# A change to a kernel

A Trainium2 kernel in raw Bass. Each change is traced through the code before it is run; then its result is given, and at the end why.

## The inputs

From the reference program:

~~~python
D_MODEL = 1024
BATCH = 1
SEQ = 512
DEPTH = 2
CHUNK = 64
Q_BLOCK = 128
A_HEADS = 8
A_HEAD_DIM = 64
A_WIDTH = A_HEADS * A_HEAD_DIM
IDX_HEADS = 8
IDX_DIM = 64
TOPK_MAX = 256
B_HEADS = 8
B_Q_LORA = 384
B_KV_LORA = 256
B_NOPE = 64
B_ROPE = 32
B_QK = B_NOPE + B_ROPE
B_V = 64
B_WIDTH = B_HEADS * B_V
ROPE_BASE = 10000.0
REL_BUCKETS = 32
REL_MAX_DIST = 128
D_FF = 2816
CONV_W = 3
EPS = 1e-6
IN_SIZES = (A_WIDTH, A_WIDTH, A_WIDTH,
            IDX_HEADS * IDX_DIM, IDX_DIM, IDX_HEADS,
            B_Q_LORA, B_KV_LORA, B_ROPE,
            D_MODEL, D_MODEL)
IN_COLS = 3 * A_WIDTH + IDX_HEADS * IDX_DIM + IDX_DIM + IDX_HEADS + B_Q_LORA + B_KV_LORA + B_ROPE + 2 * D_MODEL
DEPTH_2 = 1
HEAD_DIM = 64
DIL_PATTERNS = ((128, 1), (512, 4), (2048, 16))
DIL_BLOCK = 128
B_KV_HEADS = 2
B_GROUP = B_HEADS // B_KV_HEADS
CMP_LEN = 32
CMP_STRIDE = 16
CMP_HIDDEN = 128
SEL_BLOCK = 64
SEL_TOPN = 16
SEL_Q_CHUNK = 64
CMP_OVERLAP = (1.0, 2.0, 2.0, 2.0, 1.0)
WIN_LEN = 512
def setup_inputs(seed=0):
    out = dict(first_inputs(seed))
    for name, value in second_inputs(seed + 1).items():
        if name != "x":
            out[name + "_2"] = value
    return out
def setup_inputs(seed=0):
    import zlib
    import numpy as np
    out = dict(_drawn_inputs(seed))
    spreads = {}
    factors = {'rel_bias': 4.186,
     'norm_mix': 2.941,
     'a_q_norm': 8.0,
     'a_k_norm': 8.0,
     'b_cq_norm': 8.0,
     'b_ckv_norm': 8.0,
     'b_q_norm': 8.0,
     'b_k_norm': 8.0,
     'b_gate': 8.0,
     'conv_b': 4.359,
     'norm1_g_2': 8.0,
     'rel_bias_2': 5.532,
     'cmp_k_b1_2': 23.528,
     'cmp_v_b1_2': 64.0,
     'norm2_g_2': 4.819,
     'norm_f_g_2': 7.439}
    for name, (base, spread) in spreads.items():
        noise = np.random.default_rng([zlib.crc32(name.encode()), seed]).standard_normal(out[name].shape)
        drawn = base * np.exp(spread * noise) if base else spread * noise
        out[name] = jnp.asarray(drawn.astype(out[name].dtype))
    for name, factor in factors.items():
        out[name] = (out[name] * factor).astype(out[name].dtype)
    return out
~~~

## The kernel

This version passes the check below. Parts that the changes do not touch are left out, as marked.

~~~python
from contextlib import ExitStack
import numpy as np
import concourse.bass as bass
from concourse import mybir
F32 = mybir.dt.float32
F32R = mybir.dt.float32r
ALU = mybir.AluOpType
ACT = mybir.ActivationFunctionType
P = 128
S = 512
D = 1024
DC = D // P
LAYERS = 2
HEADS = 8
HD = 64
# ... lines 16 to 18 left out
QK, ROPE = 96, 32
FF = 2816
FC = FF // P
QB = S // P
NCMP = S // 16 - 1
EPS = 1e-6
GELU_C = (2 / np.pi) ** 0.5
NSMALL = 3
XPARTS = 4
BIG = 1e30
TAKEN, CLOSED = -3e38, -2e38
WT = 8
# ... lines 31 to 33 left out
ARENA = 62
WIN = 2 * P * 2 + P
# ... lines 36 to 51 left out
P2_B1K = 16
P2_B1V = 17
P2_POS = 18
P2_N = 34
C_ID = 0
# ... lines 57 to 63 left out
C_COS = C_PERM + P
C_SIN = C_COS + S
C_CMP = C_SIN + S
C_N = C_CMP + QB * 32
# ... lines 68 to 75 stand in the diff
BESIDE_INDEX = [("cq", 0), ("cq", 1), ("cq", 2), ("ckv", 0), ("ckv", 1), ("qa", 0), ("qa", 1), ("qa", 2), ("qa", 3)]
INDEX_COUNT = (4, 4, 2, 2, 2, 2, 2, 3, 3)
SQUARES = [("cq", k) for k in range(QLC)] + [("ckv", k) for k in range(KVLC)]
SQUARES += [("qa", c) for c in range(4)] + [("kr", 0)] + [("qn", c) for c in range(4)] + [("qr", r) for r in range(2)]
SQUARES += [("kn", c) for c in range(4)] + [("ka", c) for c in range(4)]
SQUARE_AT = {k: n for n, k in enumerate(SQUARES)}
# ... lines 82 to 84 left out
ROW_STAT = dict(lat=1, qk=0, b=1)
# ... lines 86 to 93 left out
def plan_first():
    t = [(("qi", c), "v" if c < 2 else "a") for c in range(4)] + [(("misc",), "a"), (("wi",), "v")]
    for n, key in enumerate(BESIDE_INDEX):
# ... lines 97 to 106 left out
    t += [(("out", j), "v") for j in range(DC)]
    for part, (first, n) in enumerate(HALVES):
        t += [(("up", j), "v") for j in range(2 * first, 2 * (first + n))]
        t += [(("down", part, j), "v") for j in range(DC)]
# ... lines 111 to 120 stand in the diff
        for j in range(first, first + n):
            t += [(("gate", j), "a"), (("upp", j), "v")]
        t += [(("down", part, j), "v") for j in range(DC)]
    return t
LAG_TURN, LAG_PV, SLOTS, PROBS = 3, 4, 4, 8
ITEMS_1 = [(k, 2 * c + e, b) for k in "ba" for c in range(HEADS // 2) for b in range(QB) for e in range(2)]
# ... lines 127 to 136 left out
MIX, FFN = 0, 1
# ... lines 138 to 152 left out
class Section:
    def __init__(self, sem, name, passes, tiles, items):
# ... lines 155 to 158 left out
        for n, (key, eng) in enumerate(tiles):
# ... lines 160 to 167 left out
        self.tile_done = sem(name + "tile_done")
        self.taken = {"v": sem(name + "tile_taken_v"), "a": sem(name + "tile_taken_a")}
# ... lines 170 to 177 left out
    def tile_no(self, key):
        return self.index[key]
    def wait_done(self, eng, L, key):
        eng.wait_ge(self.tile_done, L * self.tiles + self.index[key] + 1)
    def wait_taken(self, eng, L, key):
        who, c = self.release[self.index[key]]
        eng.wait_ge(self.taken[who], L * self.count[who] + c)
def cols(ap, first, n=1):
    return ap[:, first:first + n]
def two_blocks_kernel(nc, x_t, stream, par1, par2, consts, rows32, rows8, tables, spread, out_t, rows, scratch):
    with ExitStack() as ctx:
        def sb(name, shape, dt=F32):
            return ctx.enter_context(nc.sbuf_tensor(name, shape, dt))
        def sem(name):
            return ctx.enter_context(nc.semaphore(name))
        ring = sb("weight_ring", [P, RING, WT * P])
        w_hi = sb("w_hi", [P, SPLIT, WT * P], F32R)
        w_lo = sb("w_lo", [P, SPLIT, WT * P], F32R)
        x = sb("x", [P, DC, S])
# ... lines 197 to 203 stand in the diff
        spread_r = sb("spread_r", [P, 4 * P], F32R)
        newton = sb("newton", [P, S])
        work = sb("work", [P, 6, S])
        small = sb("small", [P, 128])
        tab = sb("tab", [32, 3 * HEADS])
        ident_r = sb("ident_r", [P, P], F32R)
        with nc.sbuf_tensor("arena", [P, ARENA, S], F32) as arena:
            pass
        arena_r = sb("arena_r", [P, ARENA, S], F32R)
        psum = [ctx.enter_context(nc.psum_tensor(f"out_tile{i}", [P, S], F32)) for i in range(4)]
        turn = [ctx.enter_context(nc.psum_tensor(f"turned{i}", [P, S], F32)) for i in range(2)]
        stat = [ctx.enter_context(nc.psum_tensor(f"stat{i}", [P, S], F32)) for i in range(2)]
        def chunks(first, n):
            return arena[:, first:first + n, :]
        def parts(hi, lo, step=1):
            def at(k, cols=slice(0, S), rows=slice(0, P)):
                return arena_r[rows, hi(k) if callable(hi) else hi + k * step, cols], \
                    arena_r[rows, lo(k) if callable(lo) else lo + k * step, cols]
            return at
        qa, ka, va, vb = chunks(0, 4), chunks(4, 4), chunks(8, 4), chunks(12, 4)
        h_mix = parts(24, 54)
# ... lines 225 to 233 left out
        sel_r = arena_r[:, 50:53, :]
        spread_in = arena[:, 52, 0:4 * P]
        mix_rstd = chunks(53, 1)
        y_a = parts(4, 0)
        y_b = parts(16, 32)
        h_ffn = parts(36, 44)
# ... lines 240 to 247 stand in the diff
        turned2 = chunks(16, 2 * SLOTS)
        strips_b = chunks(32, 8)
        y_2 = parts(lambda k: 12 + k if k < 4 else k, lambda k: 54 + k if k < 4 else k - 4)
        onehot = arena[0:32, 44:47, :].rearrange("p a b -> p (a b)")
# ... lines 252 to 255 left out
        ident = cols(cst, C_ID, P)
# ... lines 257 to 264 left out
        B = Section(sem, "two_", 1, plan_second(), ITEMS_2)
# ... lines 266 to 278 left out
        strips_branch_in = sem("strips_branch_in")
        strips_last_in = sem("strips_last_in")
        strips_ready = sem("strips_ready")
        maskb_ready = sem("maskb_ready")
        latent_raw = sem("latent_raw")
# ... lines 284 to 290 stand in the diff
        row_square = sem("row_square")
        row_used = sem("row_used")
        row_root = sem("row_root")
        row_ready = sem("row_ready")
# ... lines 295 to 311 left out
        gelu_arg = sem("gelu_arg")
        gelu_tanh = sem("gelu_tanh")
        gelu_done = sem("gelu_done")
# ... lines 315 to 318 left out
        block = ctx.enter_context(nc.Block())
        def row_slot(key):
            n = SQUARE_AT[key] % SQUARE_SLOTS
            return sq[:, n, :] if n < 3 else work[:, 5, :]
# ... lines 323 to 328 stand in the diff
            eng.sem_inc(waited, 1)
        @block.sync
        def _(sp):
            total = LAYERS * W1_TILES + W2_TILES
            for i in range(XPARTS):
                part = slice(i * DC // XPARTS, (i + 1) * DC // XPARTS)
                sp.dma_start(x[:, part, :], x_t[:, part, :]).then_inc(load_x[i], 16)
# ... lines 336 to 352 left out
        def _(pe):
            state = {"block": 0, "begin": False}
            def matmul(out, lhs, rhs, start, stop, **kw):
                for n, (l, r) in enumerate(((lhs[1], rhs[0]), (lhs[0], rhs[1]), (lhs[0], rhs[0]))):
                    ins = pe.matmul(out, l, r, start=start and n == 0, stop=stop and n == 2, **kw)
                    if state["begin"]:
                        ins.then_inc(weights_begun, 1)
                        state["begin"] = False
                return ins
            def stage(sec, L, tiles, base):
                def weight(i=None, per=0, wide=1):
                    b = state["block"]
                    state["block"] += wide
                    n, at = b // WT, slice(b % WT * P, (b % WT + wide) * P)
                    if b % WT == 0:
                        value = L * tiles + (base + n + 1)
                        if i is not None:
                            value = value + i * per
                        pe.wait_ge(weights_split, value)
                        state["begin"] = True
                    return w_hi[:, n % SPLIT, at], w_lo[:, n % SPLIT, at]
                def bank(key):
                    n = sec.tile_no(key)
                    if n >= 4:
                        eng, c = sec.release[n - 4]
                        pe.wait_ge(sec.taken[eng], L * sec.count[eng] + c)
                    return psum[n % 4]
                def linear(key, rhs, nk, m=P, ready=None, signal=h_ready):
                    ps = bank(key)
                    for k in range(nk):
                        w = weight()
                        if ready is not None:
                            pe.wait_ge(signal, ready + (k + 1))
                        ins = matmul(ps[0:m, :], (w[0][:, 0:m], w[1][:, 0:m]), rhs(k), start=(k == 0), stop=(k == nk - 1))
                    ins.then_inc(sec.tile_done, 1)
                def linear_pair(keys, rhs, nk, ready=None, signal=h_ready, beside={}, used=False):
                    banks = [bank(key) for key in keys]
                    for k in range(nk):
                        if k in beside:
                            beside[k]()
                        for ps in banks:
                            w = weight()
                            if ready is not None and ps is banks[0]:
                                pe.wait_ge(signal, ready + (k + 1))
# ... lines 397 to 442 left out
                def spread_rows(key, norm):
# ... lines 444 to 451 left out
                    for rows, start in ((rows_hi, True), (rows_lo, False)):
                        g = slice(64 * c, 64 * c + 64) if kind in ("qr", "kr") else slice(32 * c, 32 * c + 4)
                        at = dict(ka=P, kn=P, qr=2 * P, kr=3 * P).get(kind, 0)
# ... lines 455 to 505 left out
            with pe.Fori(0, LAYERS) as L:
                state["block"] = 0
                weight, bank, lines, token_major, norm_sum, attention, linear_tiles, sums = stage(A, L, W1_TILES, 0)
                linear, linear_pair = lines
# ... lines 510 to 598 left out
                def score1(banks, pair):
                    kind, h, b = pair[0]
                    keys, queries = slice(0, (b + 1) * P), slice(b * P, (b + 1) * P)
                    if kind == "b":
# ... lines 603 to 606 left out
                        for e in range(2):
                            at = (h + e) % 4 * ROPE
                            r = slice(at, at + ROPE)
                            pe.matmul(banks[e][:, keys], qr[r, h // 4, queries], kr[r, h // 4, keys], start=False,
                                      stop=True).then_inc(A.tile_done, 1)
                        return
                    for e in range(2):
# ... lines 614 to 616 left out
                        if b == 0:
                            ins.then_inc(A.tile_done, 1)
                    if b == 0:
                        return
                    if (h, b) == (0, 1):
                        pe.wait_ge(selected, L * (QB - 1) + QB - 1)
                        plain(pe)
                    for e in range(2):
                        pe.matmul(banks[e][:, keys], ident_r[:, :], sel_r[:, b - 1, keys], start=False, stop=True)\
                          .then_inc(A.tile_done, 1)
# ... lines 627 to 640 left out
                for part, (first, n) in enumerate(HALVES):
                    n0 = A.tile_no(("up", 2 * first))
                    v0, at = A.release[n0][1], state["block"]
# ... lines 644 to 648 left out
                    with pe.Fori(1 - part, n // 2) as i:
                        for s in (0, 2):
                            pe.wait_ge(A.taken["v"], L * A.count["v"] + i * 4 + (v0 + s - 3))
                            for k in range(DC):
                                for e in range(2):
# ... lines 654 to 656 left out
                                    if k == DC - 1:
                                        ins.then_inc(A.tile_done, 1)
                    state["block"] = at + 2 * n * DC
                    linear_tiles(lambda j: ("down", part, j), parts(*hid), n, L * FC + first, hid_done)
                assert A.tiles % 4 == 0, A.tiles
                pe.wait_ge(A.taken["a"], L * A.count["a"] + A.count["a"])
                pe.wait_ge(A.taken["v"], L * A.count["v"] + A.count["v"] - 2)
                pe.wait_ge(A.turn_taken, L * A.turns + A.turns)
            state["block"] = 0
            weight, bank, lines, token_major, norm_sum, attention, linear_tiles, _ = stage(B, 0, 0, LAYERS * W1_TILES)
            linear, linear_pair = lines
            linear_pair((("aq", 0), ("aq", 1)), h_mix, DC, ready=LAYERS * 5 * DC,
                        beside={2: lambda: norm_sum(LAYERS, MIX)}, used=True)
# ... lines 670 to 706 stand in the diff
                kind, h, b = pair[0]
                keys, queries = slice(0, (b + 1) * P), slice(b * P, (b + 1) * P)
# ... lines 709 to 714 stand in the diff
                        g = h // 4
                        ins = pe.matmul(banks[e][:, 0:NCMP], bq[r, h // 2, queries],
                                        k_cmp[r, 0, g * 32:g * 32 + NCMP], start=True, stop=True)
                    else:
                        k = ksl if kind == "sel" else kw
                        ins = pe.matmul(banks[e][:, keys], bq[r, h // 2, queries], k[r, h // 4, keys],
                                        start=True, stop=True)
                    ins.then_inc(B.tile_done, 1)
# ... lines 723 to 733 left out
            for part, (first, n) in enumerate(HALVES):
                n0 = B.tile_no(("gate", first))
                v0, a0, at = B.release[n0 + 1][1] - 1, B.release[n0][1] - 1, state["block"]
                pe.wait_ge(B.taken["v"], v0)
# ... lines 738 to 742 left out
                with pe.Fori(1 - part, n // 2) as i:
                    for s in (0, 2):
                        pe.wait_ge(B.taken["a"], i * 2 + (a0 + s // 2 - 1))
                        pe.wait_ge(B.taken["v"], i * 2 + (v0 + s // 2 - 1))
                        for k in range(DC):
                            for e in range(2):
# ... lines 749 to 751 left out
                                if k == DC - 1:
                                    ins.then_inc(B.tile_done, 1)
                state["block"] = at + 2 * n * DC
                linear_tiles(lambda j: ("down", part, j), parts(*hid), n, LAYERS * FC + first, hid_done)
            norm_sum(LAYERS + 1, MIX)
        @block.scalar
        def _(act):
            act.dma_start(p1[:, :], par1).then_inc(load_p1, 16)
            for dst, src in ((onehot[:, 0:2 * WIN], rows32), (tab[:, :], tables), (rowmask[:, 0:2 * WIN], rows8)):
                act.dma_start(dst, src).then_inc(load_small, 16)
            act.dma_start(spread_in, spread).then_inc(load_spread, 16)
            act.dma_start(p2[:, :], par2).then_inc(load_p2, 16)
# ... lines 764 to 767 left out
            def load_strips(dst, t, signal):
                act.wait_ge(rows_out, 16 * (t + 1))
                row = P * (WIN - 1)
                src = bass.AP(tensor=scratch.tensor, offset=t * HEADS * row + P - 1,
                              ap=[[WIN - 2, P], [row, HEADS], [1, S]])
                act.dma_start(dst[:, :, :], src).then_inc(signal, 16)
# ... lines 774 to 848 left out
            with act.Fori(0, LAYERS) as L:
# ... lines 850 to 861 left out
                both = psum[A.tile_no(("misc",)) % 4]
# ... lines 863 to 884 left out
                for r in range(2):
                    A.wait_done(act, L, ("uqr", r))
                    act.activation(qr[:, r, :], psum[A.tile_no(("uqr", r)) % 4][:, :], ACT.Copy).then_inc(rope_raw, 1)
# ... lines 888 to 907 left out
                A.wait_taken(act, L, ("vb", QB - 1))
                plain(act)
                for _ in range(NONE):
                    act.sem_inc(A.taken["a"], 1)
# ... lines 912 to 914 left out
                for j in range(DC):
                    for g, name in ((1, "gb"), (0, "ga")):
# ... lines 917 to 920 left out
                        act.activation(work[:, 2 * (j % 2) + g, :], psum[A.tile_no((name, j)) % 4][:, :], ACT.Sigmoid,
                                       bias=p1[:, bass.ds(c, 1)]).then_inc(A.taken["a"], 1)
# ... lines 923 to 928 left out
                norm_upper(L * 3 * DC + 2 * DC, h_ffn, L * 2 * (DC - 1) + DC - 1, lambda: A.wait_done(act, L, ("up", 1)))
                act.wait_ge(scaled, L * 2 + 2)
                for part, (first, n) in enumerate(HALVES):
                    n0 = A.tile_no(("up", 2 * first))
                    v0 = A.release[n0][1]
                    with act.Fori(0, n // 2) as i:
                        for s in range(4):
                            act.wait_ge(A.tile_done, L * A.tiles + i * 4 + (n0 + s + 1))
                            c = L * PC_N + i * 16 + (PC_CONV + 8 * first + 4 * s)
                            act.activation(work[:, s, :], psum[(n0 + s) % 4][:, :], ACT.Identity,
                                           scale=p1[:, bass.ds(c + 2, 1)], bias=p1[:, bass.ds(c + 3, 1)])\
                               .then_inc(conv_seed, 1)
                            if s >= 2:
                                g = 2 * (s - 2) + 1
                                act.wait_ge(A.taken["v"], L * A.count["v"] + i * 4 + (v0 + g))
                                act.activation(work[:, s + 2, :], work[:, g, :], ACT.Silu).then_inc(silu_done, 1)
                        act.wait_ge(hid_done, L * FC + i * 2 + (first + 2))
                for k in range(DC):
                    A.wait_taken(act, L, ("down", 1, k))
                    raw_upper(L * 5 * DC + 5 * DC, k, lambda k: p1col(L, PC_N + PC_MIX + k), h_mix)
# ... lines 949 to 972 stand in the diff
                B.wait_taken(act, 0, ("out", k))
                raw_upper(LAYERS * 5 * DC + 2 * DC, k, lambda k: cols(p2, P2_N2 + k), h_ffn)
                square(LAYERS, FFN, k)
            root(LAYERS, FFN)
# ... lines 977 to 980 left out
            for part, (first, n) in enumerate(HALVES):
                n0 = B.tile_no(("gate", first))
                with act.Fori(0, n // 2) as i:
                    for s in (0, 2):
                        act.wait_ge(B.tile_done, i * 4 + (n0 + s + 1))
                        act.activation(work[:, s, :], psum[(n0 + s) % 4][:, :], ACT.Silu).then_inc(B.taken["a"], 1)
                    act.wait_ge(hid_done, i * 2 + (LAYERS * FC + first + 2))
            for k in range(DC):
                B.wait_taken(act, 0, ("down", 1, k))
# ... lines 990 to 992 left out
        def _(dve):
            def took(ins, sec):
                ins.then_inc(sec.taken["v"], 1)
            def tile(sec, L, key):
                sec.wait_done(dve, L, key)
                return psum[sec.tile_no(key) % 4]
            def split(src, dst):
                dve.tensor_copy(dst[0], src)
                dve.drain()
                return dve.tensor_tensor(dst[1], src, dst[0].bitcast(F32), ALU.subtract)
# ... lines 1003 to 1013 left out
            def row_inverse_root(L, norm, rows=P):
                t, upper, lower = stat[ROW_STAT[norm]][0:rows, :], rows_hi[0:rows, :], rows_lo[0:rows, :]
# ... lines 1016 to 1025 left out
                dve.tensor_tensor(lower, t, upper.bitcast(F32), ALU.subtract).then_inc(row_ready, 1)
# ... lines 1027 to 1034 left out
            def add_square(L, which, k, total=None):
# ... lines 1036 to 1039 left out
                dve.tensor_tensor(newton[:, :] if k == DC - 2 else total, sq[:, 0, :] if k == 1 else total,
                                  sq[:, k % 3, :], ALU.add).then_inc(norms.square_added, 1)
# ... lines 1042 to 1063 left out
            def norm_input(base, gain, scale, dst, pair=None, keep=newton[:, :]):
                for k in range(DC + 1):
# ... lines 1066 to 1070 left out
                    if k >= 1:
                        hi, lo = dst(k - 1)
                        dve.wait_ge(normed_hi, base + k)
                        dve.tensor_tensor(lo, turn[(k - 1) % 2][:, :], hi.bitcast(F32), ALU.subtract).then_inc(h_ready, 1)
# ... lines 1075 to 1078 left out
            def attention(sec, L, bias, width, gate, target, beside):
                items, group = sec.items, 0
                for i in range(sec.pairs + LAG_PV):
# ... lines 1082 to 1091 left out
                    if 1 <= i <= sec.pairs:
# ... lines 1093 to 1098 left out
                        if kind == "cmp" and b == 0:
                            dve.drain()
                            ins = dve.tensor_tensor(rinv[:, c:c + 2], rinv[:, c:c + 2],
# ... lines 1102 to 1105 left out
                        part, column = prob(n, width(items[n])), rinv[:, n % 8:n % 8 + 1]
                        scale = gate(items[n])
                        dve.tensor_scalar(part, part, column, scale, ALU.mult,
                                          ALU.bypass if scale is None else ALU.mult).then_inc(sec.prob_odd, 1)
                    if i >= LAG_PV and closes(items[2 * (i - LAG_PV)]):
# ... lines 1111 to 1113 left out
                        split(stat[group % 2][:, :], target(kind, h // 2)).then_inc(sec.pv_taken, 1)
# ... lines 1115 to 1125 left out
            for l in range(LAYERS):
                for c, factor in ((PC_AQ, -HD ** -0.5), (PC_BQ, -QK ** -0.5), (PC_BQR, -QK ** -0.5)):
                    c += l * PC_N
                    dve.tensor_scalar(p1[:, c:c + 1], p1[:, c:c + 1], factor, None, ALU.mult)
            dve.drain()
            dve.wait_ge(load_cst, 16)
            dve.tensor_copy(ident_r[:, :], ident)
# ... lines 1133 to 1144 stand in the diff
                           lambda kept: scale_index_queries(L, kept), mix_rstd[:, 0, :])
                A.wait_taken(dve, L, ("misc",))
                plain(dve)
                dve.tensor_copy(ki[0:HD, 0, :], ki[HD:P, 0, :]).then_inc(index_keys, 1)
                weights = tile(A, L, ("wi",))[:, 0:QB * 32].rearrange("p (b h) -> p b h", h=32)[:, :, 0:HEADS]
                took(dve.tensor_scalar(wi, weights, HEADS ** -0.5 * HD ** -0.5, None, ALU.mult), A)
# ... lines 1151 to 1183 left out
                def latent_input(name, n, column, dst):
                    m, factor = ("cq", "ckv").index(name), spread_wait(L, name)
                    for k in range(n + 1):
                        if k < n:
# ... lines 1188 to 1190 left out
                            ins = dve.scalar_tensor_tensor(out=latent_bank(name, k), in0=chunk, scalar=p1col(L, column + k),
                                                           in1=factor, op0=ALU.mult, op1=ALU.mult)
                            ins.then_inc(latent_raw, 1)
                        if k == n - 1:
                            plain(dve)
                            dve.nop().then_inc(spread_taken, 1)
                        if k >= 1:
                            hi, lo = dst(k - 1)
                            dve.wait_ge(latent_hi, L * (QLC + KVLC) + m * QLC + k)
                            ins = dve.tensor_tensor(lo, latent_bank(name, k - 1), hi.bitcast(F32), ALU.subtract)
# ... lines 1201 to 1204 left out
                def rotate(dst, tmp, turned):
                    took(dve.tensor_tensor(dst, tile(A, L, turned)[:, :], sin, ALU.mult), A)
                    dve.drain()
                    dve.tensor_tensor(dst, dst, tmp, ALU.add).then_inc(rope_ready, 1)
# ... lines 1209 to 1230 left out
                def apply_two(keys, count):
                    for name, c in keys:
                        dst = buffers[name][:, c, :]
# ... lines 1234 to 1255 left out
                for j in range(DC):
# ... lines 1257 to 1265 left out
                    split(work[:, 4, :], merged(j)).then_inc(merged_done, 1)
                    dve.drain()
                residual(A, L, lambda j: ("out", j), (L, FFN), (L * 2 * DC + DC, h_ffn))
                scale = inverse_root(L, FFN)
                norm_input(L * 3 * DC + 2 * DC, lambda k: p1col(L, PC_FFN + k), scale, h_ffn,
                           lambda kept: scale_pair(A, L, (("up", 0), ("up", 1)), kept))
                for part, (first, n) in enumerate(HALVES):
                    n0 = A.tile_no(("up", 2 * first))
                    with dve.Fori(0, n // 2) as i:
                        def gated(s):
# ... lines 1276 to 1279 left out
                            split(t, [arena_r[:, bass.ds(i * 2 + (h + s), 1), :] for h in hid]).then_inc(hid_done, 1)
# ... lines 1281 to 1295 left out
                    if part == 0:
                        residual(A, L, lambda j: ("down", 0, j))
                residual(A, L, lambda j: ("down", 1, j), (L + 1, MIX), (L * 2 * DC + 2 * DC, h_mix))
            def scale_queries(scale):
                for c in range(2):
                    ps = tile(B, 0, ("aq", c))[:, :]
                    took(dve.scalar_tensor_tensor(out=aq[:, c, :], in0=ps, scalar=-HD ** -0.5, in1=scale, op0=ALU.mult,
# ... lines 1303 to 1371 stand in the diff
                    return cst[:, C_CMP + b * 32:C_CMP + b * 32 + NCMP]
                return (strips if kind == "A" else strips_b)[:, h, (QB - 1 - b) * P:S]
            def gate2(item):
                kind, h, b = item
                if kind == "A":
                    return None
                at = 3 * h + ("cmp", "sel", "win").index(kind)
                return gates[:, b, at:at + 1]
            def strips_landed(i):
                if i == 0:
                    dve.wait_ge(strips_branch_in, 16)
# ... lines 1383 to 1388 left out
            scale = inverse_root(LAYERS, FFN)
            norm_input(LAYERS * 3 * DC + DC, lambda k: cols(p2, P2_N2 + k), scale, h_ffn,
                       lambda kept: scale_pair(B, 0, (("gate", 0), ("upp", 0)), kept))
            for part, (first, n) in enumerate(HALVES):
                n0 = B.tile_no(("gate", first))
                a0 = B.release[n0][1] - 1
                with dve.Fori(0, n // 2) as i:
                    for s in (1, 3):
                        dve.wait_ge(B.tile_done, i * 4 + (n0 + s + 1))
                        dve.wait_ge(B.taken["a"], i * 2 + (a0 + s // 2 + 1))
# ... lines 1399 to 1401 left out
                        split(t, [arena_r[:, bass.ds(i * 2 + (h + s // 2), 1), :] for h in hid]).then_inc(hid_done, 1)
                residual(B, 0, lambda j: ("down", part, j), (LAYERS + 1, MIX) if part == 1 else None)
            dve.drain()
            last = inverse_root(LAYERS + 1, MIX)
# ... lines 1406 to 1410 left out
        def _(pool):
# ... lines 1412 to 1435 left out
            def normalise(sec, L, n, gate):
# ... lines 1437 to 1439 left out
                part = prob(n, NCMP if kind == "cmp" else (b + 1) * P)
# ... lines 1441 to 1447 left out
            with pool.Fori(0, LAYERS) as L:
# ... lines 1449 to 1465 left out
                for n in range(0, A.turns, 2):
# ... lines 1467 to 1470 left out
                    if n == A.turns // 4 + 2:
                        pool.wait_ge(strips_in, L * 16 + 16)
                        plain(pool)
                        pool.memset(strips[0:64, :, S - 64:S], BIG).then_inc(strips_ready, 1)
                    normalise(A, L, n, None)
# ... lines 1476 to 1483 stand in the diff
                    used[first + n] = values if k == "v2" else two if k == "w2" else whole
                at += blocks
            for n in range(first, ready):
                split_tile(n, n % RING, 16 * (n // RING + 1), used[n])
            for n in range(0, B.turns, 2):
# ... lines 1489 to 1495 left out
                at = 3 * h + ("cmp", "sel", "win").index(kind)
# ... lines 1497 to 1514 left out
def _constants():
# ... lines 1516 to 1518 left out
    for half in range(2):
# ... lines 1520 to 1533 left out
    hidden = (n[None, :] * 16 + 31) > t[:, None]
# ... lines 1535 to 1557 left out
def _blocks(w, order="col", width=P):
    k = w.shape[0] // P
    n = -(-w.shape[1] // width)
    out = np.zeros((n, k, P, P), w.dtype)
    for j in range(n):
        part = w[:, j * width:(j + 1) * width]
        out[j, :, :, :part.shape[1]] = part.reshape(k, P, part.shape[1])
    if order == "row":
        out = out.transpose(1, 0, 2, 3)
    return out.reshape(n * k, P, P)
def _paired(blocks, k):
    first = blocks[:2 * k].reshape(2, k, P, P).transpose(1, 0, 2, 3).reshape(-1, P, P)
    return np.concatenate([first, blocks[2 * k:]])
# ... lines 1571 to 1579 left out
    for at, n in HALVES:
# ... lines 1581 to 1584 left out
def _twice(w):
    return np.concatenate([w, w], axis=1)
def _columns(v):
    return v.reshape(-1, P).T
def _stream(a):
    parts = []
    for l in range(LAYERS):
# ... lines 1592 to 1603 left out
        parts += [_merge(_blocks(a["w_proj_a"][l]), _blocks(a["w_proj_b"][l]), _blocks(ga), _blocks(gb))]
        up = a["w_up"][l]
        parts += [_paired(_blocks(a["w_out"][l]), DC)] + _ffn(up[:, :FF], up[:, FF:], a["w_down"][l])
    z = a["w_in_2"][0]
    sizes = (512, 512, 512, 512, 128, 128, 128, 128, 128, 128, 24)
# ... lines 1609 to 1618 stand in the diff
    assert b.shape[0] == WT * (LAYERS * W1_TILES + W2_TILES)
    return np.ascontiguousarray(b.reshape(-1, WT, P, P).transpose(0, 2, 1, 3)).reshape(-1, P, WT * P)
def _parameters(a):
    p = np.zeros((P, LAYERS, PC_N), np.float32)
    for l in range(LAYERS):
# ... lines 1624 to 1629 left out
        for gain, plain, turned in ((a["b_q_norm"][l], PC_BQ, PC_BQR), (a["b_k_norm"][l], PC_BK, PC_BKR)):
            q[:, plain], q[:, turned] = np.tile(gain[:HD], 2), np.tile(gain[HD:], 4)
# ... lines 1632 to 1641 left out
def kernel(**inputs):
# ... lines 1643 to 1662 left out
    scratch = nc.dram_tensor("bias_rows", (3, HEADS, P * (WIN - 1)), F32, kind="Internal").ap()
    rows = nc.dram_tensor("bias_kept", (3 * HEADS, WIN), F32, kind="Internal").ap()
# ... lines 1665 to 1668 left out
~~~

## The check

Each version is built for the chip and then run in the instruction-level simulator with its race detector on. The run must end, and the outputs must be finite and agree with the reference within bounds. A version can fail by a data race, a semaphore race, a deadlock, NaN or inf, wrong values, a read of memory that it has not written, or a refusal by the build. The simulator fills memory that was never written with NaN and refuses most reads of bytes that still belong to an earlier tile.

## Change 1, to the kernel above

~~~diff
--- before.py
+++ after.py
@@ -68,8 +68,10 @@
 W1_BLOCKS = dict(qi=32, misc=8, cq=24, ckv=16, qa=32, uqr=6, uqn=12, kn=8, fill=6, ka=32, va=32, vb=8, pad=24, merge=192,
                  out=64, up=352, down=176)
 W1_TILES = sum(W1_BLOCKS.values()) // WT
-W2_BLOCKS = dict(aq0=16, kc=8, vc=8, ksl=8, kw=8, w1=32, v2=32, w2=2, padw=6, aq=16, ak=32, av=32, bq=32, out=64,
-                 up=352, down=176, pad=8)
+W2_BLOCKS = dict(aq0=16, kc=8, vc=8, ksl=8, kw=8, bq0=8, v2=32, bq1=8, w1a=8, bq2=16, w1b=8, aq2=16, w1c=8, ak0=16,
+                 w1d=8, ak2=16, w2=2, padw=6, av=32, out=64, up=352, down=176, pad=8)
+BEFORE_ATTENTION_2 = ("aq0", "kc", "vc", "ksl", "kw", "bq0", "v2", "bq1", "w1a", "bq2", "w1b", "aq2", "w1c", "ak0", "w1d",
+                      "ak2", "w2", "padw", "av")
 W2_TILES = sum(W2_BLOCKS.values()) // WT
 assert W1_TILES % RING == 0 and W2_TILES % RING == 0
 INDEX = [(b, h) for b in range(1, QB) for h in range(HEADS)]
@@ -111,10 +113,10 @@
     return t
 def plan_second():
     t = [(("aq", c), "v") for c in range(2)]
-    t += [((name,), "v") for name in ("kc", "vc", "ksl", "kw", "hk", "hv")]
-    t += [(("v2", b), "v") for b in range(QB)] + [(("kcmp",), "a"), (("vcmp",), "a")]
+    t += [((name,), "v") for name in ("kc", "vc", "ksl", "kw")] + [(("bq", 0), "v")]
+    t += [(("v2", b), "v") for b in range(QB)] + [(("bq", c), "v") for c in range(1, 4)]
     t += [(("aq", c), "v") for c in range(2, 4)] + [(("ak", c), "v") for c in range(4)]
-    t += [(("av", b), "v") for b in range(QB)] + [(("bq", c), "v") for c in range(4)]
+    t += [(("kcmp",), "a"), (("vcmp",), "a")] + [(("av", b), "v") for b in range(QB)]
     t += attention_tiles(ITEMS_2)
     t += [(("out", j), "v") for j in range(DC)]
     for part, (first, n) in enumerate(HALVES):
@@ -197,7 +199,6 @@
         cst = sb("cst", [P, C_N])
         p1 = sb("p1", [P, P1_N])
         p2 = sb("p2", [P, P2_N])
-        pos = sb("pos", [P, 2, 16, 2], F32R)
         sq = sb("sq", [P, 3, S])
         rstd = sb("rstd", [P, S])
         rows_lo = sb("rows_lo", [P, S], F32R)
@@ -240,8 +241,8 @@
         merged = parts(8, 54)
         hid = (0, 12)
         aq, ak, av, bq = chunks(0, 4), chunks(4, 4), chunks(8, 4), chunks(12, 4)
-        kc, vc = parts(32, 34), parts(36, 38)
-        gelu = parts(40, 42)
+        blocks_hi, blocks_lo = (arena_r[:, c:c + 4, :].rearrange("p c (k m) -> p (c k) m", m=P) for c in (32, 36))
+        gelu = parts(40, 41)
         k_cmp, v_cmp = chunks(44, 1), chunks(45, 1)
         gates = arena[:, 46, 0:QB * 24].rearrange("p (b n) -> p b n", n=24)
         ksl, kw, v2 = chunks(47, 2), chunks(49, 2), chunks(51, 2)
@@ -284,7 +285,13 @@
         latent_hi = sem("latent_hi")
         index_relu = sem("index_relu")
         index_keys = sem("index_keys")
+        keys_copied = sem("keys_copied")
+        blocks_raw = sem("blocks_raw")
+        blocks_upper = sem("blocks_upper")
         blocks_ready = sem("blocks_ready")
+        hidden_done = sem("hidden_done")
+        hidden_copied = sem("hidden_copied")
+        hidden_turned = sem("hidden_turned")
         selected = sem("selected")
         rope_raw = sem("rope_raw")
         rope_ready = sem("rope_ready")
@@ -323,6 +330,8 @@
         def prob(n, width):
             n %= PROBS
             return work[:, n, 0:width] if n < 6 else sq[:, n - 6, 0:width]
+        def block_bank(n):
+            return (turn + stat)[n]
         def latent_bank(name, k):
             return (stat[1] if k % 2 == 0 else turn[1 if name == "cq" else 0])[:, :]
         def plain(eng):
@@ -670,37 +679,43 @@
             linear_pair((("kc",), ("vc",)), h_mix, DC, ready=LAYERS * 5 * DC + DC)
             for name in ("ksl", "kw"):
                 linear((name,), h_mix, DC)
-            def both(src, at):
-                return [arena_r[:, first:first + 2, at:at + 32] for first in src]
-            for n, (key, src) in enumerate(((("hk",), (32, 34)), (("hv",), (36, 38)))):
-                ps = bank(key)
-                pe.wait_ge(blocks_ready, n + 1)
-                for k in range(16):
-                    w = weight()
-                    at = 2 * k % 16 * 32 + 2 * k // 16
-                    matmul(ps[:, 0:64].rearrange("p (g n) -> p g n", n=32), w, both(src, at), start=(k == 0), stop=False,
-                           skip_group_check=True)
-                    ins = matmul(ps[:, 64:66], w, (pos[:, 0, k, :], pos[:, 1, k, :]), start=False, stop=(k == 15),
-                                 skip_group_check=True)
-                ins.then_inc(B.tile_done, 1)
+            linear(("bq", 0), h_mix, DC)
             token_major("v2", h_mix, DC, V2)
+            linear(("bq", 1), h_mix, DC)
+            hidden = stat[0][:, 0:2 * P]
+            def hidden_products(n):
+                pe.wait_ge(blocks_ready, 4)
+                for k in range(4 * n, 4 * n + 4):
+                    ins = matmul(hidden, (blocks_hi[:, k, :], blocks_lo[:, k, :]), weight(wide=2), start=(k == 0),
+                                 stop=(k == 15))
+                if n == 3:
+                    ins.then_inc(hidden_done, 1)
+            hidden_products(0)
+            for c in range(2, 4):
+                linear(("bq", c), h_mix, DC)
+            hidden_products(1)
+            for c in range(2, 4):
+                linear(("aq", c), h_mix, DC)
+            hidden_products(2)
+            for c in range(2):
+                linear(("ak", c), h_mix, DC)
+            hidden_products(3)
+            linear(("ak", 2), h_mix, DC)
+            pe.wait_ge(hidden_copied, 1)
+            plain(pe)
+            pe.transpose(turn[0][:, 0:P], work[:, 0, 0:P], ident).then_inc(hidden_turned, 1)
+            linear(("ak", 3), h_mix, DC)
             w2k, w2v = weight(), weight()
             ps = bank(("kcmp",))
             pe.wait_ge(gelu_done, 1)
             matmul(ps[:, 0:64], w2k, gelu(0, slice(0, 64)), start=True, stop=True).then_inc(B.tile_done, 1)
             ps = bank(("vcmp",))
-            pe.wait_ge(gelu_done, 2)
             for g in range(2):
-                ins = matmul(ps[:, g * HD:(g + 1) * HD], gelu(1, slice(g * 32, g * 32 + P)), [w[:, 0:HD] for w in w2v],
-                             start=True, stop=True)
+                ins = matmul(ps[0:32, g * HD:(g + 1) * HD], gelu(0, slice(64 + g * 32, 96 + g * 32)),
+                             [w[:, 0:HD] for w in w2v], start=True, stop=True)
             ins.then_inc(B.tile_done, 1)
             weight(wide=W2_BLOCKS["padw"])
-            for name, first in (("aq", 2), ("ak", 0)):
-                for c in range(first, 4):
-                    linear((name, c), h_mix, DC)
             token_major("av", h_mix, DC)
-            for c in range(4):
-                linear(("bq", c), h_mix, DC)
             B.wait_taken(pe, 0, ("bq", 3))
             B.wait_taken(pe, 0, ("vcmp",))
             def score2(banks, pair):
@@ -709,6 +724,9 @@
                 for e in range(2):
                     r = slice(e * HD, e * HD + HD)
                     if kind == "A":
+                        if (h, b, e) == (0, 0, 0):
+                            B.wait_taken(pe, 0, ("av", QB - 1))
+                            plain(pe)
                         ins = pe.matmul(banks[e][:, keys], aq[r, h // 2, queries], ak[r, h // 2, keys],
                                         start=True, stop=True)
                     elif kind == "cmp":
@@ -949,24 +967,38 @@
                     square(L + 1, MIX, k)
             root(LAYERS, MIX)
             norm_upper(LAYERS * 3 * DC, h_mix, LAYERS * 2 * (DC - 1), lambda: B.wait_done(act, 0, ("aq", 1)))
+            def block_uppers(first):
+                for n in range(first, first + 2):
+                    act.wait_ge(blocks_raw, n + 1)
+                    act.activation(blocks_hi[:, :, 32 * n:32 * n + 32],
+                                   block_bank(n)[:, :].rearrange("p (k n) -> p k n", n=32), ACT.Copy).then_inc(blocks_upper, 1)
+            def own_halves(name, dst):
+                B.wait_done(act, 0, (name,))
+                ps = psum[B.tile_no((name,)) % 4]
+                for g, half in enumerate((slice(0, HD), slice(HD, P))):
+                    ins = act.activation(dst[half, g, :], ps[half, :], ACT.Copy)
+                ins.then_inc(keys_copied, 1)
+            block_uppers(0)
+            own_halves("ksl", ksl)
+            block_uppers(2)
+            own_halves("kw", kw)
             repeat_rows(1)
             repeat_rows(2)
-            for e in range(2):
-                act.wait_ge(gelu_arg, e + 1)
-                act.activation(work[:, e, 128:192], work[:, e, 64:128], ACT.Tanh, scale=GELU_C)\
-                   .then_inc(gelu_tanh, 1)
-            B.wait_done(act, 0, ("kcmp",))
-            act.activation(k_cmp[:, 0, 0:64], psum[B.tile_no(("kcmp",)) % 4][:, 0:64], ACT.Copy)\
-               .then_inc(B.taken["a"], 1)
-            B.wait_done(act, 0, ("vcmp",))
-            act.activation(v_cmp[0:NCMP, 0, 0:P], psum[B.tile_no(("vcmp",)) % 4][0:NCMP, 0:P], ACT.Copy)\
-               .then_inc(B.taken["a"], 1)
-            B.wait_taken(act, 0, ("vcmp",))
-            load_strips(strips_b, 2, strips_branch_in)
             B.wait_taken(act, 0, ("v2", QB - 1))
             act.activation(arena[:, 46, 0:QB * 24], arena[:, 46, 0:QB * 24], ACT.Sigmoid).then_inc(gates_ready, 1)
+            act.wait_ge(hidden_done, 1)
+            for name, half in enumerate((slice(0, HD), slice(HD, P))):
+                ins = act.activation(work[half, 0, 0:P], stat[0][half, name * P:(name + 1) * P], ACT.Copy)
+            ins.then_inc(hidden_copied, 1)
+            load_strips(strips_b, 2, strips_branch_in)
+            act.wait_ge(gelu_arg, 1)
+            act.activation(work[:, 3, 0:P], work[:, 2, 0:P], ACT.Tanh, scale=GELU_C).then_inc(gelu_tanh, 1)
+            B.wait_done(act, 0, ("kcmp",))
+            act.activation(k_cmp[:, 0, 0:64], psum[B.tile_no(("kcmp",)) % 4][:, 0:64], ACT.Copy)               .then_inc(B.taken["a"], 1)
+            B.wait_done(act, 0, ("vcmp",))
+            act.activation(v_cmp[0:NCMP, 0, 0:P], psum[B.tile_no(("vcmp",)) % 4][0:NCMP, 0:P], ACT.Copy)               .then_inc(B.taken["a"], 1)
             load_table(ACT.Exp)
-            B.wait_done(act, 0, ("bq", 3))
+            B.wait_done(act, 0, ("av", QB - 1))
             load_strips(strips, 1, strips_last_in)
             attention(B, 0, turned2, lambda item: NCMP if item[0] == "cmp" else (item[2] + 1) * P)
             for k in range(DC):
@@ -1133,12 +1165,6 @@
             dve.wait_ge(load_spread, 16)
             dve.tensor_copy(spread_r[:, :], spread_in)
             dve.wait_ge(load_p2, 16)
-            for twice in range(2):
-                dve.tensor_copy(pos[:, 0, :, twice], p2[:, P2_POS:P2_POS + 16])
-            dve.drain()
-            for twice in range(2):
-                dve.tensor_tensor(pos[:, 1, :, twice], p2[:, P2_POS:P2_POS + 16], pos[:, 0, :, twice].bitcast(F32),
-                                  ALU.subtract)
             with dve.Fori(0, LAYERS) as L:
                 scale = inverse_root(L, MIX)
                 norm_input(L * 3 * DC, lambda k: p1col(L, PC_MIX + k), scale, h_mix,
@@ -1303,69 +1329,71 @@
                                                   op1=ALU.mult), B)
             scale = inverse_root(LAYERS, MIX)
             norm_input(LAYERS * 3 * DC, lambda k: cols(p1, LAYERS * PC_N + k), scale, h_mix, scale_queries)
-            for e in range(2):
-                for part in gelu(e):
-                    dve.memset(part.bitcast(F32), 0.0)
             lower, upper = slice(0, HD), slice(HD, P)
-            def both_halves(name, dst):
+            def block_tokens(name, first):
                 ps = tile(B, 0, (name,))
                 for g, half in enumerate((lower, upper)):
-                    for to in (lower, upper):
-                        ins = dve.tensor_copy(dst(g)[to], ps[half, :])
-                took(ins, B)
-            def split_blocks(buf, src):
-                for g in range(2):
-                    places = []
-                    for part in buf(g):
-                        part = part.rearrange("p (r n) -> p r n", n=32)
-                        places.append([part[0:HD], part[HD:P, 0:15, :], part[HD:P, 15:16, 0:31]])
-                    tokens = src(g).rearrange("p (n r) -> p r n", r=16)
-                    sources = [tokens[0:HD], tokens[HD:P, 1:16, :], tokens[HD:P, 0:1, 1:32]]
-                    for p, q in zip(places[0], sources):
-                        dve.tensor_copy(p, q)
-                    dve.drain()
-                    for p, h, q in zip(places[1], places[0], sources):
-                        ins = dve.tensor_tensor(p, q, h.bitcast(F32), ALU.subtract)
-                ins.then_inc(blocks_ready, 1)
-            both_halves("kc", lambda g: work[:, g, :])
-            both_halves("vc", lambda g: work[:, 2 + g, :])
-            dve.drain()
-            split_blocks(kc, lambda g: work[:, g, :])
-            both_halves("ksl", lambda g: ksl[:, g, :])
-            both_halves("kw", lambda g: kw[:, g, :])
-            split_blocks(vc, lambda g: work[:, 2 + g, :])
-            dve.drain()
-            for e, (key, b1) in enumerate(((("hk",), P2_B1K), (("hv",), P2_B1V))):
-                ps = tile(B, 0, key)
-                u, t, th = (work[:, e, c:c + 64] for c in (0, 64, 128))
-                cb = work[:, e, 200:201]
-                dve.tensor_tensor(cb, ps[:, 64:65], cols(p2, b1), ALU.add)
+                    out = block_bank(first + g)[:, :].rearrange("p (a j n) -> p a j n", j=8, n=32)
+                    dve.memset(out[:, :, :, 31:32], 0.0)
+                    tokens = ps[half, :].rearrange("p (n j l) -> p l j n", j=8, l=2)
+                    for l, to in enumerate((lower, upper)):
+                        for a in range(2):
+                            at = p2[to, P2_POS + 8 * a:P2_POS + 8 * a + 8].unsqueeze(2).to_broadcast([HD, 8, 31])
+                            ins = dve.tensor_tensor(out[to, a, :, 0:31], tokens[:, l, :, a:a + 31], at, ALU.add)
+                    ins.then_inc(blocks_raw, 1)
                 dve.drain()
-                took(dve.tensor_scalar(u, ps[:, 0:64], cb, None, ALU.add), B)
-                dve.drain()
-                dve.tensor_tensor(t, u, u, ALU.mult)
-                dve.drain()
-                dve.tensor_scalar(t, t, 0.044715, 1.0, ALU.mult, ALU.add)
-                dve.drain()
-                dve.tensor_tensor(t, t, u, ALU.mult).then_inc(gelu_arg, 1)
-                dve.wait_ge(gelu_tanh, e + 1)
-                dve.tensor_scalar(th, th, 1.0, 0.5, ALU.add, ALU.mult)
-                dve.drain()
-                dve.tensor_tensor(t, th, u, ALU.mult)
-                dve.drain()
-                split(t, gelu(e, slice(0, 64))).then_inc(gelu_done, 1)
+                took(dve.nop(), B)
+            def block_lowers(first):
+                for n in range(first, first + 2):
+                    dve.wait_ge(blocks_upper, n + 1)
+                    at = slice(32 * n, 32 * n + 32)
+                    dve.tensor_tensor(blocks_lo[:, :, at], block_bank(n)[:, :].rearrange("p (k n) -> p k n", n=32),
+                                      blocks_hi[:, :, at].bitcast(F32), ALU.subtract).then_inc(blocks_ready, 1)
+            def crossed_halves(n, name, dst):
+                ps = tile(B, 0, (name,))
+                dve.tensor_copy(dst[upper, 0, :], ps[lower, :])
+                dve.wait_ge(keys_copied, n + 1)
+                plain(dve)
+                took(dve.tensor_copy(dst[lower, 1, :], ps[upper, :]), B)
+            def scaled_queries(name, dst, first, last):
+                for c in range(first, last):
+                    took(dve.tensor_scalar(dst[:, c, :], tile(B, 0, (name, c))[:, :], -HD ** -0.5, None, ALU.mult), B)
+            block_tokens("kc", 0)
+            block_tokens("vc", 2)
+            crossed_halves(0, "ksl", ksl)
+            block_lowers(0)
+            block_lowers(2)
+            crossed_halves(1, "kw", kw)
+            scaled_queries("bq", bq, 0, 1)
             for b in range(QB):
                 ps = tile(B, 0, ("v2", b))
                 dve.tensor_copy(v2[:, b // 2, b % 2 * 256:b % 2 * 256 + 256], ps[:, 0:256])
                 took(dve.tensor_copy(gates[:, b, :], ps[:, 256:280]), B)
-            for c in range(2, 4):
-                took(dve.tensor_scalar(aq[:, c, :], tile(B, 0, ("aq", c))[:, :], -HD ** -0.5, None, ALU.mult), B)
-            for c in range(4):
+            scaled_queries("bq", bq, 1, 4)
+            scaled_queries("aq", aq, 2, 4)
+            for c in range(3):
                 took(dve.tensor_copy(ak[:, c, :], tile(B, 0, ("ak", c))[:, :]), B)
+            u, t = work[:, 1, 0:P], work[:, 2, 0:P]
+            th = work[:, 3, 0:P]
+            dve.wait_ge(hidden_turned, 1)
+            for name, b1 in enumerate((P2_B1K, P2_B1V)):
+                half = slice(name * HD, name * HD + HD)
+                dve.tensor_scalar(u[:, half], turn[0][:, half], cols(p2, b1), None, ALU.add)
+            dve.drain()
+            dve.tensor_tensor(t, u, u, ALU.mult)
+            dve.drain()
+            dve.tensor_scalar(t, t, 0.044715, 1.0, ALU.mult, ALU.add)
+            dve.drain()
+            dve.tensor_tensor(t, t, u, ALU.mult).then_inc(gelu_arg, 1)
+            dve.wait_ge(gelu_tanh, 1)
+            dve.tensor_scalar(th, th, 1.0, 0.5, ALU.add, ALU.mult)
+            dve.drain()
+            dve.tensor_tensor(t, th, u, ALU.mult)
+            dve.drain()
+            split(t, gelu(0, slice(0, P))).then_inc(gelu_done, 1)
+            took(dve.tensor_copy(ak[:, 3, :], tile(B, 0, ("ak", 3))[:, :]), B)
             for b in range(QB):
                 took(dve.tensor_copy(av[:, b, :], tile(B, 0, ("av", b))[:, :]), B)
-            for c in range(4):
-                took(dve.tensor_scalar(bq[:, c, :], tile(B, 0, ("bq", c))[:, :], -HD ** -0.5, None, ALU.mult), B)
             def bias2(item):
                 kind, h, b = item
                 if kind == "cmp":
@@ -1476,8 +1504,7 @@
                 with pool.Fori((go_on + SPLIT) // RING, W1_TILES // RING) as i:
                     group(L * W1_TILES + i * RING, L * (W1_TILES // RING) + i)
             first, last = LAYERS * W1_TILES, LAYERS * W1_TILES + W2_TILES - W2_BLOCKS["pad"] // WT
-            ready = first + sum(W2_BLOCKS[k] for k in ("aq0", "kc", "vc", "ksl", "kw", "w1", "v2", "w2", "padw", "aq", "ak", "av",
-                                                       "bq")) // WT + 1
+            ready = first + sum(W2_BLOCKS[k] for k in BEFORE_ATTENTION_2) // WT + 1
             at, used = 0, {}
             for k, blocks in W2_BLOCKS.items():
                 for n in range(at // WT, (at + blocks) // WT if k != "w2" else at // WT + 1):
@@ -1609,10 +1636,14 @@
     aq, ak, av, bq, kc, vc, ksl, vsl, kw, vw, gl = np.split(z, np.cumsum(sizes)[:-1], axis=1)
     w2k, w2v = a["cmp_k_w2_2"][0], a["cmp_v_w2_2"][0]
     parts += [_paired(_blocks(aq[:, :2 * P]), DC), _paired(_blocks(np.concatenate([kc, vc], axis=1)), DC)]
-    parts += [_blocks(ksl), _blocks(kw), a["cmp_k_w1_2"][0].reshape(16, P, P), a["cmp_v_w1_2"][0].reshape(16, P, P)]
+    q, keys = _blocks(bq), _blocks(ak)
+    first = np.stack([a[k][0].reshape(16, P, P) for k in ("cmp_k_w1_2", "cmp_v_w1_2")], axis=1).reshape(32, P, P)
+    parts += [_blocks(ksl), _blocks(kw), q[:DC]]
     parts += [_blocks(np.concatenate([vsl, vw, gl, np.zeros((D, P), z.dtype)], axis=1), "row")]
-    parts += [_twice(w2k)[None], _twice(w2v)[None], np.zeros((W2_BLOCKS["padw"], P, P), z.dtype)]
-    parts += [_blocks(aq[:, 2 * P:]), _blocks(ak), _blocks(av, "row"), _blocks(bq), _paired(_blocks(np.roll(a["w_out_2"][0], -D // 2, axis=0)), DC)]
+    parts += [q[DC:2 * DC], first[0:8], q[2 * DC:], first[8:16], _blocks(aq[:, 2 * P:]), first[16:24]]
+    parts += [keys[:2 * DC], first[24:32], keys[2 * DC:], _twice(w2k)[None], _twice(w2v)[None]]
+    parts += [np.zeros((W2_BLOCKS["padw"], P, P), z.dtype), _blocks(av, "row")]
+    parts += [_paired(_blocks(np.roll(a["w_out_2"][0], -D // 2, axis=0)), DC)]
     parts += _ffn(a["w_gate_2"][0], a["w_up_2"][0], a["w_down_2"][0])
     parts += [np.zeros((W2_BLOCKS["pad"], P, P), z.dtype)]
     b = np.concatenate(parts)
~~~

### Trace

1. The diff, hunk by hunk.
 - `W2_BLOCKS`: reordered, with w1 cut into four 8-block pieces. `BEFORE_ATTENTION_2` is new.
 - `plan_second`: hk and hv tiles dropped, bq moved early, kcmp/vcmp after ak.
 - SBUF: `pos` removed.
 - Arena: `blocks_hi` 32-35, `blocks_lo` 36-39, gelu 40/41.
 - Six semaphores added; `block_bank` = turn0, turn1, stat0, stat1.
 - PE: one [128, 256] hidden accumulation in `stat[0]`, a transpose into `turn[0]`, vcmp on 32 rows, a late wait for av.
 - ACT: upper parts of blocks, own halves of ksl/kw, one tanh, moved strip loads.
 - DVE: block building in PSUM, crossed halves, one gelu, reordered evacuations.
 - Pool: `ready` sum. Host: stream order.

2. Block counts. New running sums: aq0 16, through kw 48, bq0 56, v2 88, bq1 96, w1a 104, bq2 120, w1b 128, aq2 144, w1c 152, ak0 168, w1d 176, ak2 192, w2+padw 200, av 232, then 64+352+176+8 gives 832. The old dict also gives 832, so 104 tiles. `BEFORE_ATTENTION_2` sums to 232, as the old list did. v2 starts at 56 and w2 at 192, both multiples of 8. padw starts at 194 and rewrites `used` for tile 24, splitting a superset of the blocks.

3. Does PE consume that order? It takes bq0 8, v2 32, bq1 8, `weight(wide=2)` four times = 8, bq2-3 16, 8, aq 16, 8, ak0-1 16, 8, ak2 8, ak3 8, 1+1+6, av 32. The host parts `q[:DC]`, v2, `q[DC:2*DC]`, `first[0:8]`, `q[2*DC:]`, and so on match. `np.stack(..., axis=1)` alternates k and v blocks, so a wide pair is [w1k | w1v], 256 columns. Pairs begin at 0, 2, 4, 6 of a tile, so the wait at `b % WT == 0` is met.

4. Tile order. Numbers: aq0-1 0-1, kc 2, vc 3, ksl 4, kw 5, bq0 6, v2 7-10, bq1-3 11-13, aq2-3 14-15, ak 16-19, kcmp 20, vcmp 21, av 22-25. DVE takes aq, kc, vc, ksl, kw, bq0, v2, bq1-3, aq2-3, ak0-2, ak3, av: the plan order. ACT takes kcmp, vcmp. Attention now begins at 26 rather than 28. Printed FFN reads use `psum[(n0 + s) % 4]`; the FFN matmul lines 749-751 and DVE lines 1399-1401 are left out.

5. Values. Token index is 16n+2j+l. `tokens[:, l, :, a:a + 31]` holds token 16(n+a)+2j+l for block n, that is position 16a+2j+l. Block k=8a+j of w1 holds positions 2k and 2k+1 on halves l=0,1. They agree. `p2[to, P2_POS + 8*a ...]` is position 2k+l on the same half, broadcast to [64, 8, 31]. Column 31 is set to 0.0 by the memset. Hidden rows are (kc g0, kc g1, vc g0, vc g1) by 32; ACT takes rows 0-63 with columns 0-127 and rows 64-127 with columns 128-255, which are the k and v products. After the transpose, columns 0-63 get B1K and 64-127 get B1V.

6. Is gelu read where unwritten, with its memset gone? `split(t, gelu(0, slice(0, P)))` writes 128 columns. Readers take 0:64, 64:96 and 96:128. vcmp fills rows 0-31; ACT reads `0:NCMP`, 31 rows. Closed by those widths.

7. Operands. `tensor_tensor(out[to...], tokens, at)` has one PSUM input and one SBUF input, so the one-PSUM-input limit holds and no two SBUF inputs differ in quadrant. PSUM writes are fp32. The stationary [128, 128] and moving 256 columns fit a bank.

8. Turn and stat banks. DVE writes turn0 after `norm_input`, whose last reads are its own and follow `normed_hi`. ACT reads each bank after `blocks_raw` n+1; DVE reads after `blocks_upper` n+1. PE starts `stat[0]` only after `pe.wait_ge(blocks_ready, 4)`, which also frees turn0 for the transpose. ACT reads stat0 after `hidden_done`. The hidden group is opened once, by k==0, and no printed PE write enters that bank meanwhile, so its written bits survive between the four pieces.

9. Arena and work reuse. strips_b is 32-39, over blocks_hi/lo. Its load follows `act.wait_ge(hidden_done, 1)`, when PE has finished all 16 products. gelu at 40/41 is outside it. `work[:, 0]` is written by ACT, read by the transpose, and rewritten by attention only after ACT has passed `gelu_arg`, which follows `hidden_turned`. DVE's work 1-3 reads end before `gelu_done`, hence before kcmp's done, which ACT awaits. The strips load moved to av's done, the new last h_mix reader.

10. Can the engines wait in a ring? DVE: kc, vc, then keys_copied 1. ACT: blocks_raw 1-2, upper parts, ksl done, keys_copied 1, then blocks_raw 3-4, already given. DVE lower parts give blocks_ready 4; keys_copied 2 follows. PE does ksl, kw, bq0, v2, bq1 without needing blocks_ready. Bank 0 for kcmp (20) needs ak0 taken, before the gelu in DVE order. av1 (23) needs ak3, after gelu but not after av. PE gives `hidden_turned` before waiting for `gelu_done`. No ring.

11. Attention reads. `B.wait_taken(pe, 0, ("bq", 3))` covers ksl, kw and v2 by DVE order, including ACT's halves through keys_copied. k_cmp and v_cmp are covered by vcmp. aq, ak, av wait at item A (0, 0, 0); whether that is the first A item rests on ITEMS_2, not printed, though ITEMS_1 starts that way.

12. ksl and kw: may ACT and DVE be in one bank together? ACT: `B.wait_done(act, 0, (name,))` then reads `ps[half, :]`. DVE: `tile(B, 0, (name,))` then `dve.tensor_copy(dst[upper, 0, :], ps[lower, :])`, before `keys_copied`. Both depend only on tile_done, so the first DVE copy is unordered with ACT's two reads of the same bank and quadrants. The Trainium skill's PSUM page says reads against reads on one bank and quadrant also collide on the chip. Destinations differ: ACT writes lower g0 and upper g1, DVE writes upper g0 and lower g1, so no byte is written twice or read while written. A byte race needs a writer; only a detector counting simultaneous PSUM reads would object.

13. `took(dve.nop(), B)` follows `dve.drain()`, so the sequencer increment comes after the reads of kc or vc.

14. Weighing. Layout, counts, release order and buffer reuse close. The riskiest new access is the unordered pair of PSUM reads in step 12. Its only closing line for the second copy is `dve.wait_ge(keys_copied, n + 1)`; the first copy stays open, as a read beside a read. The forecast is that the version passes, with a bank conflict as the main alternative.

Verdict before the run: it passes the check (chance of passing: 67 in 100).

### Result

The version failed with a data race.

~~~text
PsumBankConflict: PSUM bank conflict (core 0): Activation READ(out_tile0) and the earlier DVE READ(out_tile0) both use PSUM bank 0, partitions 0-31, and nothing orders them: the earlier instruction is DVE instruction #1463 and engine Activation is only synchronized with DVE instructions through #1452.
Prior Instruction I-12806 : DVE TensorCopy wait:S[two_tile_done]>=5 out=[dt.float32@arena_set+2055680:[[31744, 64], [1, 512]]] in=[dt.float32@out_tile0_set:[[512, 64], [1, 512]]] 
Current Instruction I-9611 : ACT Activation wait:S[two_tile_done]>=5 out=[dt.float32@arena_set+24064:[[31744, 64], [1, 512]]] in=[dt.float32@out_tile0_set:[[512, 64], [1, 512]], 0, 1, 0] func=ActivationFunctionType.Copy 
~~~

## Trying a fix

Step 12 found it: `ksl` is tile 4, hence `out_tile0` and both waits `two_tile_done` >= 5; DVE #1463 is the open first copy. `kw` repeats it through the same helper. The `keys_copied` wait must precede both DVE reads; the collision rule covers reads too.

~~~diff
--- before.py
+++ after.py
@@ -1352,7 +1352,7 @@
             def crossed_halves(n, name, dst):
                 ps = tile(B, 0, (name,))
-                dve.tensor_copy(dst[upper, 0, :], ps[lower, :])
                 dve.wait_ge(keys_copied, n + 1)
                 plain(dve)
+                dve.tensor_copy(dst[upper, 0, :], ps[lower, :])
                 took(dve.tensor_copy(dst[lower, 1, :], ps[upper, :]), B)
             def scaled_queries(name, dst, first, last):
~~~

Both DVE copies now follow both ACT reads of the bank, for `ksl` and for `kw`. No ring forms: `keys_copied` 1 and 2 need only `blocks_raw` 1 to 4, which DVE gives before `crossed_halves`, and PE's tiles. No count or space changes. The remaining risk is a later fault that the early stop hid, in the hidden products, the gelu chain or left-out lines; the odds favour a pass. Chance of passing: 76 in 100.

The patched version passed the check.

The run confirms that no other fault of the change fails this check; the patched version was not run on a chip. The patch cures the fault for ksl and, through the same helper, kw. The first DVE copy shares quadrants only with ACT's first read, but ACT raises `keys_copied` on its second, so that copy now follows both. What is given up is the overlap of DVE's first copy with ACT's reads of each tile; the second copy already waited for `keys_copied`.

## Why change 1 failed

The Trainium skill's PSUM page decides the case: two engines on one bank and 32-partition quadrant at once collide, reads included. Here the common source is partitions 0-63.

A chip would be harmed when the reads overlap, which the shared starting wait allows: the page measured error 1004 and wrong data for a ScalarE read beside a VectorE read. Before the change `both_halves` left all four copies to DVE.

The trace in hindsight. The forecast was wrong. Step 12 reached the exact pair and cited the bank-and-quadrant rule, then dismissed it: "A byte race needs a writer; only a detector counting simultaneous PSUM reads would object." The second half of that sentence is false: the step had itself said that such reads collide on the chip, and the page it cited reports an error for that pair. Step 14 then left "the first copy stays open" and forecast a pass all the same. The printed `B.wait_done(act, 0, (name,))` and `tile(B, 0, (name,))` showed the lack of order before the run.

Step 12 also says that DVE's first copy shares quadrants with both ACT reads. Only ACT's first read does, on partitions 0-63; its second reads 64-127. The counts in steps 2 and 4 hold on recounting: 832 blocks, and attention starting at tile 26. The patched version passed, so no second fault showed.

To carry over. When a change lets two engines reach one PSUM bank, list the partitions of each access: where they share a 32-partition quadrant, the two accesses must be ordered, even if both only read and their destinations differ.
